# A change to a kernel

A Trainium2 kernel in raw Bass. Each change is traced through the code before it is run; then its result is given, and at the end why.

## The inputs

From the reference program:

~~~python
D_MODEL = 1024
BATCH = 1
SEQ = 256
DEPTH = 2
HEAD_DIM = 64
MLA_HEADS = 8
MLA_Q_RANK = 256
MLA_KV_RANK = 128
MLA_NOPE = 64
MLA_ROPE = 32
MLA_V = 64
DSA_HEADS = 4
IDX_HEADS = 8
IDX_DIM = 32
DSA_TOPK_MAX = 256
DIL_CONFIGS = ((128, 1), (512, 4), (2048, 16))
DIL_HEADS = 4
MIX_WIDTH = (MLA_HEADS + DSA_HEADS + DIL_HEADS) * HEAD_DIM
ROPE_THETA = 500000.0
ROT_HEAD_DIMS = HEAD_DIM // 4
ROT_IDX_DIMS = IDX_DIM // 4
Q_BLOCK = 128
N_GROUPS = 4
EXPERTS_PER_GROUP = 8
TOP_K_IN_GROUP = 2
EXPERT_HIDDEN = 256
DEEPNORM_ALPHA = (2.0 * DEPTH) ** 0.25
DEEPNORM_BETA = (8.0 * DEPTH) ** -0.25
LN_EPS = 1e-5
RMS_EPS = 1e-6
NEG_INF = -1e30
IN_SPLITS = (MLA_Q_RANK, MLA_KV_RANK, MLA_ROPE,
             DSA_HEADS * HEAD_DIM, HEAD_DIM, HEAD_DIM,
             IDX_HEADS * IDX_DIM, IDX_DIM, IDX_HEADS,
             3 * len(DIL_CONFIGS) * DIL_HEADS * HEAD_DIM)
IN_COLS = sum(IN_SPLITS)
GRID_W = 64
CTX_LEN = 256
N_MIXERS = 3
D_FF = 4 * D_MODEL
GLA_HEADS = 4
def setup_inputs(seed=0):
    out = dict(first_inputs(seed))
    for name, value in second_inputs(seed + 1).items():
        if name != "x":
            out[name + "_2"] = value
    return out
def setup_inputs(seed=0):
    import zlib
    import numpy as np
    out = dict(_drawn_inputs(seed))
    spreads = {}
    factors = {'mla_q_norm': 8.0,
     'mla_kv_norm': 8.0,
     'router_group_b': 8.0,
     'router_expert_b': 7.84,
     'gla_b_a2_2': 5.053,
     'gla_norm_2': 23.309,
     'ssd_conv_b_2': 8.0,
     'ssd_d_2': 8.0,
     'ssd_norm_2': 27.277}
    for name, (base, spread) in spreads.items():
        noise = np.random.default_rng([zlib.crc32(name.encode()), seed]).standard_normal(out[name].shape)
        drawn = base * np.exp(spread * noise) if base else spread * noise
        out[name] = __import__('jax').numpy.asarray(drawn.astype(out[name].dtype))
    for name, factor in factors.items():
        out[name] = (out[name] * factor).astype(out[name].dtype)
    return out
~~~

## The kernel

This version passes the check below. Parts that the changes do not touch are left out, as marked.

~~~python
import math
from contextlib import ExitStack
import numpy as np
import concourse.bass as bass
from concourse import mybir
F32 = mybir.dt.float32
F32R = mybir.dt.float32r
I32 = mybir.dt.int32
ALU = mybir.AluOpType
ACT = mybir.ActivationFunctionType
AX = mybir.AxisListType.X
P = 128
D = 1024
KT = D // P
SEQ = 256
TT = SEQ // P
DEPTH = 2
ALPHA = (2.0 * DEPTH) ** 0.25
LN_EPS, RMS_EPS = 1e-5, 1e-6
# ... lines 20 to 27 left out
CHUNK = 512
# ... lines 29 to 76 left out
def bc(ap, axis, n):
    v = ap.unsqueeze(axis)
    shape = list(v.shape)
    shape[axis] = n
    return v.broadcast_to(shape)
class Ring:
# ... lines 83 to 86 left out
    def plan(self, key, bank):
        self.at[key] = (bank, self.uses[bank])
        self.uses[bank] += 1
    def bank(self, key):
        return self.at[key][0]
    def claim(self, eng, key, l=0, step=0):
        b, i = self.at[key]
        eng.wait_ge(self.empty[b], l * self.uses[b] + (i + 1) + step)
    def filled(self, eng, key, l=0, step=0):
        b, i = self.at[key]
        eng.wait_ge(self.full[b], l * self.uses[b] + (i + 2) + step)
    def read(self, eng, key, l=0, step=0):
        b, i = self.at[key]
        eng.wait_ge(self.empty[b], l * self.uses[b] + (i + 2) + step)
    def fill_done(self, ins, key):
        ins.then_inc(self.full[self.at[key][0]], 1)
    def read_done(self, ins, key):
        ins.then_inc(self.empty[self.at[key][0]], 1)
def plan_block1(full, empty):
    r = Ring(full, empty)
    keys = []
# ... lines 108 to 156 left out
def block1(nc, io, c, XA, dram_ada):
    X = XA[:, 0:TT, :]
    with ExitStack() as ctx:
        place = [ctx]
        def sb(name, shape, dt=F32):
            return place[0].enter_context(nc.sbuf_tensor(name, shape, dt))
        def sem(name):
            return ctx.enter_context(nc.semaphore(name))
        ident, tab = c["ident"], c["tab"]
        bank = c["banks"]
# ... lines 167 to 171 left out
        MX = sb("MX", [P, 12, 4])
        SM = sb("SM", [P, 12, 4])
        ST = sb("ST", [P, 64])
# ... lines 175 to 250 left out
        sq_in, sq_out = sem("a_var"), sem("a_std")
# ... lines 252 to 302 left out
        def _(sp):
            for s in full + empty + used + [xs_free, xg_free, combined]:
                sp.sem_inc(s, 1)
            sp.sem_inc(start, 1)
            sp.dma_start(MASK[:], io["masks"]).then_inc(mask_in, 16)
            sp.dma_start(RC[:], io["route"]).then_inc(mask_in, 16)
            with sp.Fori(0, DEPTH, 1) as l:
                for n in range(NCH):
                    if n >= 2:
                        r.filled(sp, last_use[n - 2], l)
                    else:
                        sp.wait_ge((xs_free, xg_free)[n], l + 1)
                    for half in range(2):
                        src, dst = chunk_src(l, n, half)
                        sp.dma_start(dst, src).then_inc(w_in[n % 2], 16)
                sp.wait_ge(o_ready, l + 1)
                def load(q, k, ids, on):
                    sp.wait_ge(used[k], l * QUADS + (TURN_OF[q] + 1))
                    for part in range(1 if k == 2 and q >= MQ else 2):
                        if q < MQ:
                            g0, g1 = (2 * part, 2 * part + 2) if k == 2 else (0, 4)
                            src, dst = piece(k, part, l * NEXP + (4 * q + g0), g0, g1)
                            sp.dma_start(dst, src).then_inc(landed[k], 16)
                        else:
                            for g in range(4):
                                src, dst = piece(k, part, l * NEXP + ids[g], g, g + 1)
                                sp.dma_start(dst, src, cond=on[g]).then_inc(landed[k], 16)
                for k in range(3):
                    load(0, k, None, None)
                for a, o in STEPS_E:
                    ids = on = None
                    if o is not None:
                        if o == MQ:
                            sp.wait_ge(ids_rdy, l + 1)
# ... lines 337 to 350 left out
        def _(pool):
# ... lines 352 to 354 left out
            with pool.Fori(0, DEPTH, 1) as l:
# ... lines 356 to 362 left out
                pool.dma_start(GN[:, 0:QR].unsqueeze(1), io["mla_q_norm"][lay, :].partition_broadcast(P)).then_inc(consts_in, 16)
                pool.dma_start(GN[:, QR:QR + KVR].unsqueeze(1), io["mla_kv_norm"][lay, :].partition_broadcast(P)).then_inc(consts_in, 16)
# ... lines 365 to 369 left out
                pool.dma_start(RB[:, 0:GROUPS].unsqueeze(1), io["router_group_b"][lay, :].partition_broadcast(P)).then_inc(consts_in, 16)
                pool.dma_start(RB[:, GROUPS:].unsqueeze(1),
                               io["router_expert_b"].rearrange("l g e -> l (g e)")[lay, :].partition_broadcast(P)).then_inc(consts_in, 16)
                for n, name in enumerate(("ln1_g", "ln1_b")):
                    pool.dma_start(LN[:, n, :].unsqueeze(1), io[name][lay, :].partition_broadcast(P)).then_inc(ln_in, 16)
# ... lines 375 to 381 left out
                for s in range(2):
                    for a in range(2):
                        for b in range(2):
                            kind = 3 * a + b
                            pool.dma_start(c["acols"][:, lay, 2 * a + b, :, s],
                                           dram_ada.rearrange("l s (a k p) -> l s a p k", k=KT, p=P)[lay, s, kind].rearrange("o p k -> p o k"),
                                           allow_slow_non_contiguous=True).then_inc(acol_in, 16)
# ... lines 389 to 396 left out
                for n, name in enumerate(("ln2_g", "ln2_b")):
                    pool.dma_start(LN[:, n, :].unsqueeze(1), io[name][lay, :].partition_broadcast(P)).then_inc(ln_in, 16)
# ... lines 399 to 703 left out
        def _(act):
# ... lines 705 to 731 left out
            def deviation(l, nth, t):
                act.wait_ge(sq_in, 5 * l + 2 * nth + t + 1)
                c0 = t if nth else 1
                nc.scalar.activation(ST[:, 10 + c0:11 + c0], ST[:, 8 + c0:9 + c0], ACT.Sqrt).then_inc(sq_out, 1)
# ... lines 736 to 739 left out
            with act.Fori(0, DEPTH, 1) as l:
# ... lines 741 to 743 left out
                for n in range(N_IN):
# ... lines 745 to 748 left out
                    if n == 0:
                        act.wait_ge(sq_in, 5 * l + 2)
                        nc.scalar.activation(ST[:, 4:8], ST[:, 0:4], ACT.Sqrt).then_inc(sq_out, 1)
# ... lines 752 to 780 left out
                def weights_of(u):
                    n = (u % 2 + 1) * P
                    act.wait_ge(smax, l * 12 + (u + 1))
                    for h in range(4):
                        last = nc.scalar.activation(PR[:, u % 3, h, 0:n], PR[:, u % 3, h, 0:n], ACT.Exp,
                                                    bias=MX[:, u, h:h + 1], scale=1.0, accum_out=SM[:, u, h:h + 1])
# ... lines 787 to 809 left out
                def high_rows(l, t):
                    act.wait_ge(x_ready, 2 * TT * l + TT + t + 1)
                    nc.scalar.activation(XH[:, t], X[:, t, :].rearrange("p (n k) -> p k n", k=KT), ACT.Copy).then_inc(xh_done, 1)
# ... lines 813 to 835 left out
                def turned(q):
                    key = ("hT", q)
                    copy(l, key, H[q // MQ][:], bank[r.bank(key)][:, 0:2 * P].rearrange("p (f n) -> p f n", f=2))
# ... lines 839 to 861 left out
        def _(v):
# ... lines 863 to 888 left out
            def layer_norm(l, nth, t):
# ... lines 890 to 892 left out
                nc.vector.tensor_scalar(ST[:, 8 + t:9 + t], MV[:, t, 1:2], LN_EPS, None, ALU.add).then_inc(sq_in, 1)
# ... lines 894 to 896 left out
                v.wait_ge(sq_out, 5 * l + 2 * nth + t + 1)
# ... lines 898 to 994 left out
            nc.vector.memset(ST[:, 9:10], 1.0).then_inc(sq_in, 1)
            nc.vector.memset(ABIAS[:], 0.0).then_inc(abias_zero, 1)
            with v.Fori(0, DEPTH, 1) as l:
# ... lines 998 to 1004 left out
                nc.vector.tensor_scalar(ST[:, 0:4], ST[:, 0:4], RMS_EPS, None, ALU.add).then_inc(sq_in, 1)
                v.wait_ge(sq_out, 5 * l + 2)
# ... lines 1007 to 1061 left out
                for u in range(12):
# ... lines 1063 to 1080 left out
                    if u == 9:
# ... lines 1082 to 1085 left out
                        nc.vector.tensor_tensor(DW[:, 0], bc(DW[:, 2, :, 0, :], 2, 3),
                                                MX[:, 4:10, :].rearrange("p (g t) h -> p t g h", g=3), ALU.subtract).then_inc(dilm, 1)
# ... lines 1088 to 1143 left out
                nc.vector.tensor_tensor(RT[:, 1, :, 0:GROUPS], lg, bc(gmax, 2, GROUPS), ALU.subtract).then_inc(rexp_in, 1)
# ... lines 1145 to 1216 left out
def setup(nc, io, c, X):
    ident, snake, ramp, tab = c["ident"], c["snake"], c["ramp"], c["tab"]
    with ExitStack() as ctx:
        def sb(name, shape, dt=F32):
            return ctx.enter_context(nc.sbuf_tensor(name, shape, dt))
# ... lines 1222 to 1233 left out
        def _(sp):
            sp.dma_start(posi[:].unsqueeze(2), io["positions"].rearrange("b (t p) -> p t b", p=P), allow_slow_non_contiguous=True).then_inc(loaded, 16)
            sp.dma_start(freq[:], io["freqs"].partition_broadcast(P)).then_inc(loaded, 16)
            sp.dma_start(ramp[:], io["ramp"].partition_broadcast(P)).then_inc(loaded, 16)
            sp.dma_start(ident[:], io["ident"]).then_inc(loaded, 16)
            sp.dma_start(snake[:], io["snake"]).then_inc(loaded, 16)
            sp.dma_start(X[:], io["x"][0].rearrange("(t p) n -> p t n", p=P)).then_inc(loaded, 16)
            sp.dma_start(vecs[:, :, 0], io["c_2"][0].rearrange("(k p) -> p k", p=P), allow_slow_non_contiguous=True).then_inc(loaded, 16)
            sp.dma_start(vecs[:, :, 1], io["c_ctx_2"].rearrange("(k p) -> p k", p=P), allow_slow_non_contiguous=True).then_inc(loaded, 16)
            sp.wait_ge(loaded, 128)
# ... lines 1244 to 1277 left out
def constants(nc, ctx):
    def sb(name, shape):
        return ctx.enter_context(nc.sbuf_tensor(name, shape, F32))
# ... lines 1281 to 1284 left out
SLOTS = 2
NEGCLAMP = 43.0
GH, GK, GV, GR = 4, 128, 256, 16
# ... lines 1288 to 1296 left out
ADA = 6 * D
class Stage:
    def __init__(self, src, width, last):
        self.src, self.width, self.last = src, width, last
NB = 8
PIECES = 4
# ... lines 1303 to 1310 stand in the diff
        if b + 1 < NB:
            out += [("f1", b + 1, j) for j in range(4)]
        out += [("f2", b, n, kp) for n in range(2) for kp in range(2)]
    return out
def plan_block2(full, empty):
    r = Ring(full, empty)
    keys = []
    def turned(tag):
        return [("uT", tag, k) for k in range(KT)]
    def split(tag, nt):
        return [("uT", tag, s, j) for s in range(nt // 2) for j in range(4)]
    def plan_ffn(i):
        nt = 4 if i == 0 else 2
        sums = 0
        for kind, b, *rest in mlp_steps():
            if kind == "f1":
                r.plan(("f1", i, 4 * b + rest[0]), rest[0] % (2 if nt == 4 else 4))
            elif rest[1] == 1 and (nt == 4 or b == NB - 1):
                for t in range(nt):
                    r.plan(("f2", i, b, rest[0], t), 2 + sums % 6 if nt == 4 else 4 + sums)
                    sums += 1
    keys += split("m0", 4)
    keys += [("ga",)] + [("gl", h, z) for h in range(GH) for z in range(2)]
    keys += [("gq", h) for h in range(GH)] + [("gk", h) for h in range(GH)]
# ... lines 1335 to 1340 left out
    def head_out(h):
        return [("go", h, s) for s in range(2)]
    for n, k in enumerate(keys):
        r.plan(k, n % 8)
# ... lines 1345 to 1347 left out
    for (what, half), heads in zip((("gv", 0), ("gv", 1), ("gg", 0), ("gg", 1)), beside):
        for n, k in enumerate(along(what, half, range(4))):
            r.plan(k, 1 + n)
        for k in heads:
# ... lines 1352 to 1360 stand in the diff
        r.plan(("uT", "m1", s, j), b)
    keys = [("dt",), ("dtT",)]
    conv = []
# ... lines 1364 to 1370 left out
    keys += conv
    for n, k in enumerate(keys):
        r.plan(k, n % 8)
    def plan_group(g):
        r.plan(("cb", g), g % 2)
        r.plan(("ss", g), 2)
        r.plan(("sz", g), 3)
    plan_group(0)
    for g in range(SG_):
        r.plan(("yo", g), 4 + g % 2)
# ... lines 1381 to 1388 left out
    keys = [("sy", n, t) for n in range(2) for t in range(2)] + split("f1", 2)
# ... lines 1390 to 1396 left out
def plan_chunks(io):
# ... lines 1398 to 1403 left out
    def ffn(i):
        nt = 4 if i == 0 else 2
        for q, (kind, b, *rest) in enumerate(mlp_steps()):
            if q % 4 == 0:
                split = 64 * i + q + 4
# ... lines 1409 to 1441 left out
def block2(nc, io, c, XA, dram_cum, dram_ada):
    with ExitStack() as ctx:
        def sb(name, shape, dt=F32):
            return ctx.enter_context(nc.sbuf_tensor(name, shape, dt))
        def sem(name):
            return ctx.enter_context(nc.semaphore(name))
        ident, snake, bank = c["ident"], c["snake"], c["banks"]
        with ExitStack() as low:
            XLO = low.enter_context(nc.sbuf_tensor("XLO", [P, KT, 2 * SEQ], F32R))
            WLO = low.enter_context(nc.sbuf_tensor("WLO", [P, SLOTS, KT, CHUNK], F32R))
# ... lines 1452 to 1454 left out
        W = sb("W", [P, SLOTS, KT, CHUNK])
        MB = sb("MB", [P, 2, 2, D])
        LNP = sb("LNP", [P, 2, D])
        NEGM = sb("NEGM", [P, 2, P])
        YI = sb("YI", [P, 2, 256])
        NGC = sb("NGC", [P, 2 * KT])
        GCOL = sb("GCOL", [P, 3, 2, KT])
        FOLD = sb("FOLD", [P, KT, 2])
# ... lines 1463 to 1468 stand in the diff
        ARENA = 26624
        with ExitStack() as mlp:
            def ml(name, shape, dt=F32R):
                return mlp.enter_context(nc.sbuf_tensor(name, shape, dt))
# ... lines 1473 to 1480 left out
        with ExitStack() as conv:
            for name, n in (("ahead_of_XHI", 14336), ("XHI", 4096), ("ahead_of_PHI", 5120), ("PHI", 3072)):
                part = conv.enter_context(nc.sbuf_tensor(name, [P, n], F32R))
# ... lines 1484 to 1486 left out
        with ExitStack() as gla:
            for name, n in (("ahead_of_XHO", 16384), ("XHO", 4096)):
                part = gla.enter_context(nc.sbuf_tensor(name, [P, n], F32R))
            XHO = part[:].rearrange("p (k n) -> p k n", k=KT)
        A_ = sb("ARENA", [P, ARENA])
        cur = [0]
        def carve(n):
            a = cur[0]
            cur[0] += n
            assert cur[0] <= ARENA, cur[0]
            return A_[:, a:a + n]
        QD = carve(2048).rearrange("p (h n) -> p h n", h=GH)
        KD = carve(2048).rearrange("p (h n) -> p h n", h=GH)
        V = carve(4096).rearrange("p (t n) -> p t n", t=4)
        G = carve(4096).rearrange("p (t n) -> p t n", t=4)
        lg = carve(4096)
        LG = lg.rearrange("p (h z n) -> p h z n", h=GH, z=2)
        OT = lg.rearrange("p (h t n) -> p h t n", h=GH, t=4)
        HAT = carve(4096).rearrange("p (b z a n) -> p b z a n", b=2, z=2, a=2)
        KTOK = carve(2048).rearrange("p (b z c n) -> p b z c n", b=2, z=2, c=4)
        AM = carve(1024).rearrange("p (b n) -> p b n", b=2)
        S = carve(512).rearrange("p (z n) -> p z n", z=2)
# ... lines 1509 to 1515 stand in the diff
        def entering(h, s):
            if h % 2 == 0:
                return SRS[:, s]
# ... lines 1519 to 1521 left out
        BDL = carve(2048).rearrange("p (g n) -> p g n", g=SG_)
        CDL = carve(2048).rearrange("p (g n) -> p g n", g=SG_)
        XTOK = carve(8192).rearrange("p (t n) -> p t n", t=4)
        BTOK = carve(2048).rearrange("p (t g n) -> p t g n", t=2, g=SG_)
        SEGW = carve(4096).rearrange("p (b j h n) -> p b j h n", b=2, j=2, h=4)
        CBC = carve(4096).rearrange("p (b z h n) -> p b z h n", b=2, z=2, h=4)
        SEGD = carve(2048).rearrange("p (j z h n) -> p j z h n", j=2, z=2, h=4)
        SSB = carve(512)
        Z = carve(1024).rearrange("p (b t n) -> p b t n", b=2, t=2)
        CDS = A_[0:32, 21760:22272].rearrange("p (z n) -> p z n", z=2)
        DTL = A_[0:2 * SH, 21760:22272]
        XW = MB[:, :, 1, :].rearrange("p b (t n) -> p b t n", t=2)
# ... lines 1534 to 1537 left out
        CW = A_[:, o + 3088:o + 3280].rearrange("p (m k) -> p m k", k=6)
# ... lines 1539 to 1547 left out
        NCUM = sb("NCUM", [P, 2, 64])
# ... lines 1549 to 1555 left out
        landed = [sem(f"b_weights_landed{s}") for s in range(SLOTS)]
# ... lines 1557 to 1569 left out
        ssd_in = sem("b_ssd_small")
        ng_in = sem("b_norm_gain")
        gn_in = sem("b_gate_weights")
        gain_in = sem("b_gla_gain")
# ... lines 1574 to 1580 stand in the diff
        high_done = sem("b_x_high_part")
        dt_hi, dt_lo = sem("b_dt_weights_high"), sem("b_dt_weights_low")
        x_rdy = sem("b_x_ready")
        sq_in, sq_out = sem("b_var"), sem("b_std")
# ... lines 1585 to 1590 left out
        o_rdy = sem("b_gla_out")
# ... lines 1592 to 1605 left out
        go_hi = sem("b_gla_out_high_part")
# ... lines 1607 to 1666 left out
        def _(sp):
            for s in full + empty:
                sp.sem_inc(s, 1)
            sp.sem_inc(start, 1)
            for n, key in enumerate(order):
                if n >= SLOTS:
                    old = order[n - SLOTS]
                    if chunks[old].last is None:
                        sp.wait_ge(part_done, partial.index(old) + 1)
                    elif isinstance(chunks[old].last, int):
                        sp.wait_ge(lo_done, chunks[old].last)
                    else:
                        r.filled(sp, chunks[old].last)
                for half in range(2):
                    if key[0] == "f2":
                        dst = rows_view(n % SLOTS)[:, 2 * half:2 * half + 2, :]
                        src = chunks[key].src[:, 2 * half:2 * half + 2, :]
                    else:
# ... lines 1685 to 1690 stand in the diff
            pool.dma_start(GB2[:], io["gla_b_a2_2"][0].rearrange("z (h p) -> p (z h)", p=P), allow_slow_non_contiguous=True).then_inc(rows_in, 16)
            pool.dma_start(TRI, io["tri"]).then_inc(w2_in, 16)
            pool.dma_start(RST, io["restart"].partition_broadcast(P)).then_inc(w2_in, 16)
            pool.dma_start(NEGM[:], io["neg"]).then_inc(w2_in, 16)
            def ln_load(i, j):
                n = 2 * i + j
                if n:
# ... lines 1698 to 1709 stand in the diff
            pool.wait_ge(w2_zero, 1)
            for z in range(2):
# ... lines 1712 to 1726 stand in the diff
            ln_load(0, 0)
            ln_load(0, 1)
            r.filled(pool, ("f1", 0, 4 * NB - 1))
            for k in range(SCONV):
                pool.dma_start(CVR[k:k + 1, :], io["ssd_conv_w_2"][0, k:k + 1, :]).then_inc(conv_in, 16)
            pool.dma_start(CVR[5:6, :], io["ssd_conv_b_2"][0:1, :]).then_inc(conv_in, 16)
            pool.dma_start(DROW[:, 0, :], io["ssd_dt_bias_2"].rearrange("a z h -> a (z h)")[0, :].partition_broadcast(P)).then_inc(ssd_in, 16)
# ... lines 1734 to 1740 stand in the diff
            pool.dma_start(dram_cum.rearrange("z h n -> h z n"), CDS[:]).then_inc(cum_st, 16)
            pool.wait_ge(cum_st, 16)
            pool.wait_ge(xd_rdy, NX + 2 * SG_)
            r.filled(pool, ("xt", NX + SG_ - 1))
            for g in range(SG_):
# ... lines 1746 to 1748 left out
                for z in range(2):
                    pool.dma_start(CBC[:, g % 2, z], dram_cum[z, 4 * g:4 * g + 4, :].partition_broadcast(P)).then_inc(cbc_in[g % 2], 16)
            ln_load(1, 1)
        @block.tensor
        def _(pe):
            pe.wait_ge(start, 1)
            def weights(key):
                n = number[key]
                pe.wait_ge(landed[n % SLOTS], 32 * (n // SLOTS + 1))
                return W[:, n % SLOTS]
            def mm(key, cols, lhs, rhs, start=True, stop=True, rows=P):
                return nc.tensor.matmul(bank[r.bank(key)][0:rows, cols[0]:cols[1]], lhs, rhs, start=start, stop=stop)
            def turn(key, j, src):
# ... lines 1762 to 1769 stand in the diff
                        ready(k)
                    for t in range(nt):
                        if snaked and t < 2:
                            last = mm(key, (t * P, (t + 1) * P), src(t, k), snake[:])
                        else:
                            last = turn(key, t, src(t, k))
                    r.fill_done(last, key)
            def x_tile(t, k):
                return XA[:, t, k * P:(k + 1) * P]
            def turned_x(tag, nt, snaked, before):
                for s in range(nt // 2):
                    if before is not None:
                        pe.wait_ge(x_rdy, before + 2 * s + 2)
                    for j in range(4):
                        key = ("uT", tag, s, j)
                        r.claim(pe, key)
                        for k in (2 * j, 2 * j + 1):
                            for t in (2 * s, 2 * s + 1):
                                c = 2 * (k % 2) + t % 2
                                if snaked and t < 2:
# ... lines 1790 to 1793 left out
            def out_tile(t, k):
# ... lines 1795 to 1945 left out
            part("gg", 0, (0, 1))
            head_out(0)
            head_states(1)
            part("gg", 0, (2, 3))
            head_out(1)
            part("gg", 1, (0, 1))
            head_pre(2)
            part("gg", 1, (2,))
            head_pre(3)
            part("gg", 1, (3,))
            for t in range(4):
# ... lines 1957 to 1965 stand in the diff
            part("gy", 1, (3,), (0,))
            part("gy", 1, (3,), (1,))
            for t in (2, 3):
                part("gy", 1, range(4), (t,))
# ... lines 1970 to 1976 left out
            turned_x("m1", 4, True, X_LN[0])
            n = number[("dt",)] % SLOTS
# ... lines 1979 to 1981 left out
            for k in range(KT):
                if k % 2 == 0:
                    pe.wait_ge(x_low, 4 + k // 2 + 1)
                for z, (a, x) in enumerate(((PHI[:, 2], XHI), (PHI[:, 2], XLO), (WLO[:, n], XHI))):
# ... lines 1986 to 2120 left out
        def _(act):
# ... lines 2122 to 2125 left out
            def turned(tag, nt, lay, kind):
                for k in range(KT):
                    key = ("uT", tag, k)
                    b = bank[r.bank(key)]
                    r.filled(act, key)
                    if kind is None:
                        last = nc.scalar.activation(UT[:, k, 0:nt * P], b[:, 0:nt * P], ACT.Copy)
                    else:
                        for s in range(nt // 2):
                            last = nc.scalar.activation(UT[:, k, s * SEQ:(s + 1) * SEQ], b[:, s * SEQ:(s + 1) * SEQ], ACT.Identity,
                                                        bias=acols[:, lay, kind, k, s:s + 1], scale=acols[:, lay, kind + 1, k, s:s + 1])
                    r.read_done(last, key)
            def split(tag, s, lay, kind, high):
                for j in range(4):
                    key = ("uT", tag, s, j)
                    r.filled(act, key)
                    for k in (2 * j, 2 * j + 1):
                        last = nc.scalar.activation(high[:, k, s * SEQ:(s + 1) * SEQ], bank[r.bank(key)][:, (k % 2) * SEQ:(k % 2 + 1) * SEQ],
                                                    ACT.Identity, bias=acols[:, lay, kind, k, s:s + 1], scale=acols[:, lay, kind + 1, k, s:s + 1])
                    last.then_inc(high_done, 1)
            def high_parts(i, q0, q1):
                for q, (kind, b, *rest) in tuple(enumerate(STEPS_F))[q0:q1]:
                    if q % 4 == 0:
                        n = number[(kind, i, b)]
                        act.wait_ge(landed[n % SLOTS], 32 * (n // SLOTS + 1))
                    if q >= PIECES:
                        piece_used(act, i, q - PIECES)
                    nc.scalar.activation(piece_view(WPH, q), piece_src(i, q), ACT.Copy).then_inc(hi_done, 1)
            def std(n, a, b):
                act.wait_ge(sq_in, n)
                nc.scalar.activation(ST[:, 16 + a:16 + b], ST[:, a:b], ACT.Sqrt).then_inc(sq_out, 1)
            act.wait_ge(cols_rdy, 1)
            def high_piece(p):
                if p == 0 or gp_chunk(p) != gp_chunk(p - 1):
                    n = gp_chunk(p)
                    act.wait_ge(landed[n % SLOTS], 32 * (n // SLOTS + 1))
                if p >= 4:
                    gp_used(act, p - 4)
                nc.scalar.activation(gp_high(p), gp_raw(p), ACT.Copy).then_inc(g_hi, 1)
# ... lines 2165 to 2173 left out
            for h in range(GH):
                nc.scalar.activation(LSG[:, h, :], LSG[:, h, :], ACT.Ln, bias=1.0).then_inc(lsg_out, 1)
# ... lines 2176 to 2193 left out
            for h in range(GH):
                high_piece(4 + h)
                copy(("gq", h), QD[:, h, :], bank[r.bank(("gq", h))][:, :], scale=GK ** -0.5)
# ... lines 2197 to 2210 left out
            part("gv", 1, range(4))
            high_piece(20)
            key_turns(1)
            for p in (21, 22, 23):
# ... lines 2215 to 2233 stand in the diff
            act.wait_ge(folded, 1)
            for s in range(2):
                for t in (2 * s, 2 * s + 1):
                    std(SQ_LN[0] + t, t, t + 1)
                split("f0", s, 0, 2, UH)
            high_parts(0, PIECES, len(STEPS_F))
            copy(("cw",), CW, bank[r.bank(("cw",))][:, 0:192].rearrange("p (m k) -> p m k", k=6))
            std(SQ_LN[1], 0, 2)
            split("m1", 0, 1, 0, XHI)
            std(SQ_LN[1] + 1, 2, 4)
            n = number[("dt",)]
            act.wait_ge(landed[n % SLOTS], 32 * (n // SLOTS + 1))
            nc.scalar.activation(PHI[:, 2, :, 0:2 * SH], W[:, n % SLOTS, :, 0:2 * SH], ACT.Copy).then_inc(dt_hi, 1)
            split("m1", 1, 1, 0, XHI)
            def conv_high(m):
                n = number[("sc", m // 4)]
                if m % 4 == 0:
                    act.wait_ge(landed[n % SLOTS], 32 * (n // SLOTS + 1))
                if m >= 2:
                    r.filled(act, ("sc", m - 3) if m >= 3 else ("dt",))
                nc.scalar.activation(PHI[:, m % 3], W[:, n % SLOTS, :, (m % 4) * P:(m % 4 + 1) * P], ACT.Copy).then_inc(conv_hi, 1)
# ... lines 2255 to 2273 left out
            for m in range(NX + 2 * SG_ + 1):
# ... lines 2275 to 2282 left out
                if m >= 1:
# ... lines 2284 to 2288 left out
                    bias = CW[:, q, 5:6]
                    if q < NX:
                        nc.scalar.activation(XD[:, q % 2, :].rearrange("p (s n) -> p s n", s=2), acc, ACT.Silu, bias=bias).then_inc(xd_rdy, 1)
                    elif q < NX + SG_:
                        nc.scalar.activation(BDL[:, q - NX, :], acc[:, 0, :], ACT.Silu, bias=bias)
                        nc.scalar.activation(XD[:, q % 2, SEQ:2 * SEQ], acc[:, 1, :], ACT.Silu, bias=bias).then_inc(xd_rdy, 1)
                    else:
                        nc.scalar.activation(CDL[:, q - NX - SG_, :], acc[:, 0, :], ACT.Silu, bias=bias).then_inc(xd_rdy, 1)
# ... lines 2297 to 2310 left out
            def segments(g):
# ... lines 2312 to 2314 left out
                for jt in range(2):
                    it = 1 - jt
                    for h in range(4):
                        col = jt * SH + 4 * g + h
                        nc.scalar.activation(SEGW[:, g % 2, jt, h, it * P:(it + 1) * P], CBC[:, g % 2, jt, h, it * P:(it + 1) * P], ACT.Exp,
                                             bias=NCUM[:, jt, col:col + 1])
# ... lines 2321 to 2336 left out
            def turned_out(g):
# ... lines 2338 to 2340 left out
                for q in range(2):
                    k = 2 * g + q
                    last = nc.scalar.activation(XTOK[:, 2 + q, g * SEQ:(g + 1) * SEQ], b[:, q * SEQ:(q + 1) * SEQ], ACT.Copy,
                                                scale=NGC[:, k:k + 1])
# ... lines 2345 to 2366 left out
        def _(v):
# ... lines 2368 to 2371 left out
            def variances(t0, t1):
# ... lines 2373 to 2376 left out
                nc.vector.tensor_scalar(ST[:, t0:t1], MV[:, t0:t1, 1], LN_EPS, None, ALU.add).then_inc(sq_in, 1)
            def normalize(nsq, t0, t1):
                variances(t0, t1)
                v.wait_ge(sq_out, nsq)
                nc.vector.reciprocal(ST[:, 32 + t0:32 + t1], ST[:, 16 + t0:16 + t1])
                v.drain()
                for t in range(t0, t1):
                    nc.vector.tensor_scalar(XA[:, t, :], XA[:, t, :], MV[:, t, 0:1], ST[:, 32 + t:33 + t],
                                            ALU.subtract, ALU.mult).then_inc(x_rdy, 1)
# ... lines 2386 to 2390 left out
            def lows(tag, s, lay, kind, high, low, done, first):
                sl = slice(s * SEQ, (s + 1) * SEQ)
                for j in range(4):
                    key = ("uT", tag, s, j)
                    v.wait_ge(high_done, first + 4 * s + j + 1)
                    for k in (2 * j, 2 * j + 1):
                        nc.vector.tensor_scalar(UT[:, k, sl], bank[r.bank(key)][:, (k % 2) * SEQ:(k % 2 + 1) * SEQ],
                                                acols[:, lay, kind + 1, k, s:s + 1], acols[:, lay, kind, k, s:s + 1], ALU.mult, ALU.add)
                    v.drain().then_inc(r.empty[r.bank(key)], 1)
# ... lines 2400 to 2406 stand in the diff
                        key = (name, *args, n, t)
                        tmp = TMPR[:, (n * nt + t) % 2, :]
                        r.filled(v, key)
                        if scale is None:
                            last = nc.vector.tensor_tensor(tmp, bank[r.bank(key)][:, :], MB[:, a, t // 2, sl], ALU.mult)
                        else:
                            last = nc.vector.scalar_tensor_tensor(tmp, bank[r.bank(key)][:, :], scale(t), MB[:, a, t // 2, sl], ALU.mult, ALU.mult)
                        r.read_done(last, key)
# ... lines 2415 to 2421 left out
            def last_norm(nth, nsq, nt):
# ... lines 2423 to 2426 left out
                v.wait_ge(sq_out, nsq)
# ... lines 2428 to 2431 left out
            def low_part(i, q):
                v.wait_ge(hi_done, 64 * i + q + 1)
                nc.vector.tensor_tensor(piece_view(WPL, q), piece_src(i, q), piece_view(WPH, q).bitcast(F32),
                                        ALU.subtract).then_inc(lo_done, 1)
            def ffn(i, nt):
# ... lines 2437 to 2451 left out
                def sums(b, n):
# ... lines 2453 to 2455 left out
                    for t in range(nt):
                        key = ("f2", i, b, n, t)
                        r.filled(v, key)
                        r.read_done(nc.vector.tensor_tensor(TMPF[:, t % 2, :], bank[r.bank(key)][:, :], MB[:, 1, t // 2, sl], ALU.mult), key)
# ... lines 2460 to 2462 left out
                        if b == NB - 1:
                            stats(t, n)
                            if n == 1 and t % 2 == 1 and i == 0:
                                normalize(SQ_LN[1] + t // 2, t - 1, t + 1)
                for q, (kind, b, *rest) in enumerate(STEPS_F):
# ... lines 2468 to 2471 left out
                        if q == 1 + nt:
                            last.then_inc(gained, 1)
                    if kind == "f1":
# ... lines 2475 to 2480 stand in the diff
            for s in range(2):
                lows("m0", s, 0, 0, XHG, XLO, g_xlow, 0)
            v.wait_ge(w2_in, 48)
            v.wait_ge(rows_in, 16)
            def gate_logits(h):
                for z in range(2):
                    key = ("gl", h, z)
                    r.filled(v, key)
                    r.read_done(nc.vector.tensor_scalar(LG[:, h, z, :], bank[r.bank(key)][:, :], GB2[:, z * GH + h:z * GH + h + 1],
                                                        None, ALU.add), key)
            def gate_logs(h):
                v.wait_ge(lsg_out, h + 1)
                L = LG[:, h].rearrange("p z n -> p (z n)")
                return nc.vector.scalar_tensor_tensor(L, L, 0.0, LSG[:, h, :], ALU.min, ALU.subtract)
# ... lines 2495 to 2551 left out
            def states(h):
                for n in range(3):
# ... lines 2554 to 2566 left out
                    r.read_done(last, key)
# ... lines 2568 to 2574 left out
            def head_taken(h):
                for s in range(2):
                    key = ("go", h, s)
                    r.filled(v, key)
                    r.read_done(nc.vector.tensor_copy(OT[:, h, 2 * s:2 * s + 2, :],
                                                      bank[r.bank(key)][:, :].rearrange("p (j n) -> p j n", j=2)), key)
            def squares(h):
                for t in range(4):
                    if t % 2 == 0:
# ... lines 2584 to 2607 stand in the diff
            head_hats(1)
            attn_mask(0)
            states(0)
            attn_mask(1)
            head_taken(0)
            states(1)
            head_cums(2)
            squares(0)
            head_hats(2)
# ... lines 2617 to 2642 stand in the diff
                nc.vector.tensor_tensor(FOLD[:], scale, bc(GCOL[:, n, 1, :], 2, 2), ALU.mult)
                v.drain()
                nc.vector.tensor_tensor(shift, shift, FOLD[:], ALU.add)
                nc.vector.tensor_tensor(scale, scale, bc(GCOL[:, n, 0, :], 2, 2), ALU.mult)
                v.drain()
            v.drain().then_inc(folded, 1)
            def gy_between(n, t):
# ... lines 2650 to 2652 left out
                if n == 1 and t % 2 == 1:
                    lows("f0", t // 2, 0, 2, UH, UL, ul_done, 8)
            residual("gy", (), 4, 0, SQ_LN[0], None, gy_between)
            ffn(0, 4)
            lows("m1", 0, 1, 0, XHI, XLO, x_low, 16)
            n = number[("dt",)] % SLOTS
            v.wait_ge(dt_hi, 1)
            nc.vector.tensor_tensor(WLO[:, n, :, 0:2 * SH], W[:, n, :, 0:2 * SH], PHI[:, 2, :, 0:2 * SH].bitcast(F32),
                                    ALU.subtract).then_inc(dt_lo, 1)
# ... lines 2662 to 2665 left out
            def conv_low(m):
                w = (slice(None), number[("sc", m // 4)] % SLOTS, slice(None), slice((m % 4) * P, (m % 4 + 1) * P))
                v.wait_ge(conv_hi, m + 1)
                nc.vector.tensor_tensor(WLO[w], W[w], PHI[:, m % 3].bitcast(F32), ALU.subtract).then_inc(conv_lo, 1)
# ... lines 2670 to 2786 left out
            nc.vector.tensor_tensor(UT[:, :, 0:SEQ], XLO[:, :, 0:SEQ].bitcast(F32), XHI[:, :, 0:SEQ].bitcast(F32), ALU.add).then_inc(x_whole, 1)
# ... lines 2788 to 2802 left out
            v.drain().then_inc(sq_in, 1)
            v.wait_ge(sq_out, SQ_RMS)
# ... lines 2805 to 2822 left out
def hybrid_kernel(nc, io, out):
    with ExitStack() as ctx:
# ... lines 2825 to 2827 left out
        dram_ada = nc.dram_tensor("ada_rows", [DEPTH, 2, ADA], F32, kind="Internal").ap()
# ... lines 2829 to 2837 left out
        def _(sp):
            sp.dma_start(out[0].rearrange("(t p) n -> p t n", p=P), X).then_inc(stored, 16)
            sp.wait_ge(stored, 16)
# ... lines 2841 to 2846 left out
    arrays, io = {}, {}
# ... lines 2848 to 2850 left out
        io[name] = nc.dram_tensor(f"in_{name}", a.shape, _mybir.dt.from_np(a.dtype), kind="ExternalInput").ap()
# ... lines 2852 to 2855 left out
~~~

## The check

Each version is built for the chip and then run in the instruction-level simulator with its race detector on. The run must end, and the outputs must be finite and agree with the reference within bounds. A version can fail by a data race, a semaphore race, a deadlock, NaN or inf, wrong values, a read of memory that it has not written, or a refusal by the build. The simulator fills memory that was never written with NaN and refuses most reads of bytes that still belong to an earlier tile. The race detector takes semaphore waits and drains, with what follows from them, as order. Queue order serves between TensorE's matmuls and transposes, except in the row-tile case below; on another engine it does not order a compute instruction's write after an earlier compute instruction's read, whatever the distance. It also counts as data races, when nothing orders them, two engines on one PSUM bank and 32-partition quadrant, reads included; two matmuls from different row tiles of one tiling mode into one bank and quadrant; and two Pool instructions in which different Q7 cores both read or both write the same 16 partitions, the cores being counted from each operand's start partition. A wait on an engine's compute instruction covers its earlier compute instructions. Most reads of SBUF or PSUM bytes last written under another tensor's name are refused, padding included.

## Change 1, to the kernel above

~~~diff
--- before.py
+++ after.py
@@ -1303,8 +1303,8 @@
 CUM_AT = 8
 TINY = 1e-37
 X_LN = (4, 8, 10, 12)
-SQ_LN = (3, 7, 10, 12)
-SQ_RMS = 9
+SQ_LN = (2, 6, 9, 11)
+SQ_RMS = 8
 def mlp_steps():
     out = [("f1", 0, j) for j in range(4)]
     for b in range(NB):
@@ -1352,9 +1352,11 @@
             r.plan(k, (5, 6, 7, 0)[turn % 4])
             turn += 1
     keys = []
-    keys += turned("o0") + [("gy", n, t) for n in range(2) for t in range(4)] + split("f0", 4)
+    keys += turned("o0") + [("gy", n, t) for n in range(2) for t in range(4)]
     for n, k in enumerate(keys):
-        r.plan(k, n % 8)
+        r.plan(k, (1 + n) % 8)
+    for k, b in zip(split("f0", 4), (1, 2, 3, 4, 0, 5, 6, 7)):
+        r.plan(k, b)
     plan_ffn(0)
     r.plan(("cw",), 0)
     for (s, j), b in zip(((s, j) for s in range(2) for j in range(4)), (0, 1, 6, 7, 2, 3, 4, 5)):
@@ -1463,6 +1465,7 @@
         RMS = sb("RMS", [P, 2, SG_])
         acols = c["acols"]
         GB2 = sb("GB2", [P, 8])
+        REPS = sb("RMS_EPS_COLUMN", [P, 1])
         ST = sb("ST2", [P, 96])
         BN = sb("BN2", [P, 4, 2, 6])
         MV = sb("MV2", [P, 4, 2])
@@ -1509,7 +1512,7 @@
         TRI = carve(256).rearrange("p (z n) -> p z n", z=2)
         RST = carve(512)
         SRS = carve(1536).rearrange("p (s z n) -> p s z n", s=3, z=2)
-        GGAIN = carve(256)
+        GGAIN = carve(256)[:, 0:2]
         AT = A_[0:2 * GR, 20480:20992]
         WA2 = A_[0:2 * GR, 20992:22016].rearrange("p (z n) -> p z n", z=2)
         LSG = V.rearrange("p t n -> p (t n)").rearrange("p (h n) -> p h n", h=GH)
@@ -1574,7 +1577,8 @@
         cum_st = sem("b_cum_stored")
         cbc_in = [sem(f"b_cum_spread{s}") for s in range(2)]
         sums_in = sem("b_sum_matrices")
-        mb_in = sem("b_ada_gains")
+        mb_in, mb2_in = sem("b_ada_gains"), sem("b_ada_gains_second_layer")
+        hd_out = sem("b_head_std")
         cols_rdy = sem("b_ada_cols")
         gcol_in, folded = sem("b_ln_columns"), sem("b_ada_cols_folded")
         gained = sem("b_ln_gain_applied")
@@ -1685,6 +1689,10 @@
                         dst = W[:, n % SLOTS, 4 * half:4 * half + 4, 0:chunks[key].width]
                         src = chunks[key].src[:, 4 * half:4 * half + 4, :]
                     sp.dma_start(dst, src).then_inc(landed[n % SLOTS], 16)
+                if n >= SLOTS and old == ("gg", 1):
+                    for a in range(2):
+                        for s in range(2):
+                            sp.dma_start(MB[:, a, s, :], dram_ada[0, s, (2 + 3 * a) * D:(3 + 3 * a) * D].partition_broadcast(P)).then_inc(mb_in, 16)
         @block.gpsimd
         def _(pool):
             pool.wait_ge(start, 1)
@@ -1698,12 +1706,10 @@
                     pool.wait_ge(gained, n)
                 pool.dma_start(LNP[:, 0, :], io["ln_g_2"][i, j, :].partition_broadcast(P)).then_inc(ln_in, 16)
                 pool.dma_start(LNP[:, 1, :], io["ln_b_2"][i, j, :].partition_broadcast(P)).then_inc(ln_in, 16)
-            def gains_load(i):
-                if i:
-                    pool.wait_ge(x_rdy, X_LN[1])
+            def gains_load():
+                pool.wait_ge(x_rdy, X_LN[1])
                 for a in range(2):
-                    for s in range(2 if i == 0 else 1):
-                        pool.dma_start(MB[:, a, s, :], dram_ada[i, s, (2 + 3 * a) * D:(3 + 3 * a) * D].partition_broadcast(P)).then_inc(mb_in, 16)
+                    pool.dma_start(MB[:, a, 0, :], dram_ada[1, 0, (2 + 3 * a) * D:(3 + 3 * a) * D].partition_broadcast(P)).then_inc(mb2_in, 16)
             def low_piece(p):
                 pool.wait_ge(g_hi, p + 1)
                 nc.gpsimd.tensor_tensor(gp_low(p), gp_raw(p), gp_high(p).bitcast(F32), ALU.subtract).then_inc(g_lo, 1)
@@ -1712,15 +1718,13 @@
                 pool.dma_start(WA2[z * GR:(z + 1) * GR, z, :], io["gla_w_a2_2"][0, z]).then_inc(gn_in, 16)
             for p in range(4):
                 low_piece(p)
-            pool.dma_start(GGAIN, io["gla_norm_2"][0, :].partition_broadcast(P)).then_inc(gain_in, 16)
+            pool.dma_start(GGAIN, io["gla_norm_2"][0].rearrange("(k p) -> p k", p=P), allow_slow_non_contiguous=True).then_inc(gain_in, 16)
             for n in range(3):
                 for q, name in enumerate(("ln_g_2", "ln_b_2")):
                     pool.dma_start(GCOL[:, n, q, :], io[name][n // 2, n % 2].rearrange("(k p) -> p k", p=P),
                                    allow_slow_non_contiguous=True).then_inc(gcol_in, 16)
             for p in range(4, YP):
                 low_piece(p)
-            r.filled(pool, ("gg", 1, 3))
-            gains_load(0)
             for p in range(YP, len(GP)):
                 low_piece(p)
             r.filled(pool, ("gy", 1, 3))
@@ -1734,7 +1738,7 @@
             pool.dma_start(DROW[:, 1, :], io["ssd_a_log_2"].rearrange("a z h -> a (z h)")[0, :].partition_broadcast(P)).then_inc(ssd_in, 16)
             pool.dma_start(DROW[:, 2, 0:SH], io["ssd_d_2"][0, :].partition_broadcast(P)).then_inc(ssd_in, 16)
             pool.dma_start(NGC[:], io["ssd_norm_2"][0].rearrange("(k p) -> p k", p=P), allow_slow_non_contiguous=True).then_inc(ng_in, 16)
-            gains_load(1)
+            gains_load()
             pool.dma_start(SUMS, io["sums"]).then_inc(sums_in, 16)
             ln_load(1, 0)
             r.read(pool, ("cd",))
@@ -1762,8 +1766,8 @@
                 m = src.shape[1]
                 k = src.shape[0]
                 return nc.tensor.transpose(bank[r.bank(key)][0:m, j * P:j * P + k], src, ident[0:k, 0:k])
-            def turned(tag, src, nt, snaked, ready=None):
-                for k in range(KT):
+            def turned(tag, src, nt, snaked, ready=None, ks=range(KT)):
+                for k in ks:
                     key = ("uT", tag, k)
                     r.claim(pe, key)
                     if ready is not None:
@@ -1957,9 +1961,10 @@
                 r.read(pe, ("gv", 1, t))
             head_states(2)
             head_states(3)
+            turned("o0", out_tile, 4, True, lambda k: pe.wait_ge(o_rdy, 1), range(0, 4))
             head_out(2)
             head_out(3)
-            turned("o0", out_tile, 4, True, lambda k: pe.wait_ge(o_rdy, 1 if k < KT // 2 else 2))
+            turned("o0", out_tile, 4, True, lambda k: pe.wait_ge(o_rdy, k // 2), range(4, KT))
             await_turned("o0")
             part("gy", 0, range(4))
             part("gy", 1, (0, 1, 2), (0, 1))
@@ -2215,19 +2220,35 @@
                 high_piece(p)
             part("gg", 0, range(4))
             high_piece(24)
+            def out_high(k):
+                key = ("uT", "o0", k)
+                r.filled(act, key)
+                nc.scalar.activation(XHO[:, k, :], bank[r.bank(key)][:, :], ACT.Copy, scale=GGAIN[:, k % 2:k % 2 + 1]).then_inc(go_hi, 1)
+            def head_std(h):
+                for s in range(2):
+                    key = ("go", h, s)
+                    r.filled(act, key)
+                    for j in range(2):
+                        t = 2 * s + j
+                        nc.scalar.activation(OT[:, h, t, :], bank[r.bank(key)][:, j * GV:(j + 1) * GV], ACT.Square, scale=GV ** -0.5,
+                                             accum_out=ST[:, 4 * h + t:4 * h + t + 1])
+                act.drain()
+                nc.scalar.activation(ST[:, 16 + 4 * h:20 + 4 * h], ST[:, 4 * h:4 * h + 4], ACT.Sqrt, bias=REPS[:, 0:1]).then_inc(hd_out, 1)
             decays(2)
             decays(3)
+            std(1, 0, 8)
             key_turns(2)
             key_turns(3)
-            std(1, 0, 8)
             part("gg", 1, range(4))
+            act.wait_ge(gain_in, 16)
+            for k in range(0, 4):
+                out_high(k)
+            head_std(2)
             for p in range(YP, YP + 4):
                 high_piece(p)
-            std(2, 8, 16)
-            for k in range(KT):
-                key = ("uT", "o0", k)
-                r.filled(act, key)
-                nc.scalar.activation(XHO[:, k, :], bank[r.bank(key)][:, :], ACT.Copy).then_inc(go_hi, 1)
+            head_std(3)
+            for k in range(4, KT):
+                out_high(k)
             for p in range(YP + 4, len(GP)):
                 high_piece(p)
             high_parts(0, 0, PIECES)
@@ -2400,7 +2421,7 @@
                     nc.vector.tensor_tensor(low[:, 2 * j:2 * j + 2, sl], UT[:, 2 * j:2 * j + 2, sl], high[:, 2 * j:2 * j + 2, sl].bitcast(F32),
                                             ALU.subtract).then_inc(done, 1)
             def residual(name, args, nt, a, nsq, scale=None, between=None):
-                v.wait_ge(mb_in, 64 if name == "gy" else 96)
+                v.wait_ge(*((mb_in, 64) if name == "gy" else (mb2_in, 32)))
                 for n in range(2):
                     sl = slice(n * CHUNK, (n + 1) * CHUNK)
                     for t in range(nt):
@@ -2475,6 +2496,7 @@
                         hidden(b, rest[0])
                     elif rest[1] == 1:
                         sums(b, rest[0])
+            nc.vector.memset(REPS[:], RMS_EPS)
             nc.vector.memset(WA2, 0.0).then_inc(w2_zero, 1)
             nc.vector.tensor_scalar(acols[:, :, 1::2], acols[:, :, 1::2], 1.0, None, ALU.add).then_inc(cols_rdy, 1)
             v.drain()
@@ -2584,24 +2606,41 @@
                         v.drain()
                     nc.vector.tensor_tensor_reduce(KD[:, 1, (t % 2) * GV:(t % 2 + 1) * GV], OT[:, h, t, :], OT[:, h, t, :], 1.0 / GV, 0.0,
                                                    ALU.mult, ALU.add, ST[:, 4 * h + t:4 * h + t + 1])
-            def gains(n):
+            def variance():
+                v.drain()
+                nc.vector.tensor_scalar(ST[:, 0:8], ST[:, 0:8], RMS_EPS, None, ALU.add).then_inc(sq_in, 1)
+            def normed():
+                v.wait_ge(sq_out, 1)
+                nc.vector.reciprocal(ST[:, 16:24], ST[:, 16:24])
+                v.drain()
                 for t in range(4):
-                    r.read(v, ("gg", n, t))
-                for t in range(4):
-                    g = G[:, t, n * CHUNK:(n + 1) * CHUNK].rearrange("p (h n) -> p h n", h=2)
-                    nc.vector.tensor_tensor(g, g, bc(GGAIN, 1, 2), ALU.mult)
-            def variance(n):
-                v.drain()
-                nc.vector.tensor_scalar(ST[:, 8 * n:8 * n + 8], ST[:, 8 * n:8 * n + 8], RMS_EPS, None, ALU.add).then_inc(sq_in, 1)
-            def normed(n):
-                v.wait_ge(sq_out, n + 1)
-                nc.vector.reciprocal(ST[:, 16 + 8 * n:24 + 8 * n], ST[:, 16 + 8 * n:24 + 8 * n])
-                v.drain()
-                for h in (2 * n, 2 * n + 1):
+                    r.read(v, ("gg", 0, t))
+                for h in range(2):
                     for t in range(4):
                         nc.vector.scalar_tensor_tensor(OT[:, h, t, :], OT[:, h, t, :], ST[:, 16 + 4 * h + t:17 + 4 * h + t],
                                                        G[:, t, h * GV:(h + 1) * GV], ALU.mult, ALU.mult)
                 v.drain().then_inc(o_rdy, 1)
+            def normed_taken(h):
+                v.wait_ge(hd_out, h - 1)
+                nc.vector.reciprocal(ST[:, 16 + 4 * h:20 + 4 * h], ST[:, 16 + 4 * h:20 + 4 * h])
+                v.drain()
+                for t in range(4):
+                    r.read(v, ("gg", 1, t))
+                for s in range(2):
+                    key = ("go", h, s)
+                    r.filled(v, key)
+                    for j in range(2):
+                        t = 2 * s + j
+                        last = nc.vector.scalar_tensor_tensor(OT[:, h, t, :], bank[r.bank(key)][:, j * GV:(j + 1) * GV],
+                                                              ST[:, 16 + 4 * h + t:17 + 4 * h + t], G[:, t, h * GV:(h + 1) * GV],
+                                                              ALU.mult, ALU.mult)
+                    r.read_done(last, key)
+                v.drain().then_inc(o_rdy, 1)
+            def out_low(k):
+                key = ("uT", "o0", k)
+                v.wait_ge(go_hi, k + 1)
+                r.read_done(nc.vector.scalar_tensor_tensor(XLO[:, k, :], bank[r.bank(key)][:, :], GGAIN[:, k % 2:k % 2 + 1],
+                                                           XHO[:, k, :].bitcast(F32), ALU.mult, ALU.subtract), key)
             head_cums(0)
             head_cums(1)
             head_hats(0)
@@ -2617,26 +2656,20 @@
             head_taken(1)
             head_cums(3)
             squares(1)
-            variance(0)
+            variance()
             head_hats(3)
             attn_mask(2)
             attn_mask(3)
+            normed()
             states(2)
             states(3)
             v.wait_ge(gain_in, 16)
-            gains(0)
-            normed(0)
-            head_taken(2)
-            gains(1)
-            head_taken(3)
-            squares(2)
-            squares(3)
-            variance(1)
-            normed(1)
-            for k in range(KT):
-                key = ("uT", "o0", k)
-                v.wait_ge(go_hi, k + 1)
-                r.read_done(nc.vector.tensor_tensor(XLO[:, k, :], bank[r.bank(key)][:, :], XHO[:, k, :].bitcast(F32), ALU.subtract), key)
+            for k in range(0, 4):
+                out_low(k)
+            normed_taken(2)
+            normed_taken(3)
+            for k in range(4, KT):
+                out_low(k)
             v.wait_ge(gcol_in, 96)
             for lay, kind, n in ((0, 2, 0), (1, 0, 1), (1, 2, 2)):
                 shift, scale = acols[:, lay, kind], acols[:, lay, kind + 1]
~~~

### Trace

1. Hunks in order.
 - `SQ_LN`, `SQ_RMS` drop by one.
 - The bank plan for o0 and gy becomes `(1 + n) % 8`. The f0 banks become 1,2,3,4,0,5,6,7.
 - `REPS` [P,1] is new. `GGAIN` narrows to two columns.
 - `mb2_in` and `hd_out` are new semaphores.
 - The first four MB loads move to the SP queue. `gains_load` keeps the second-layer loads, and `GGAIN` is loaded as columns.
 - PE `turned` takes `ks`. Turns k 0..3 now stand before `head_out(2)`, and 4..7 stand after `head_out(3)`.
 - ACT gets `out_high` and `head_std`, and `std(1, 0, 8)` moves ahead of the key turns.
 - `residual` waits on the new semaphore for later calls.
 - DVE gets the REPS memset, a single `variance`/`normed`, `normed_taken` and `out_low`.

2. sq counts. DVE now makes one increment in `variance()`, so the LN stage starts at 2: 2..5 for four tiles, then 6 and 7, RMS 8, then 9 and 11. The constants (2, 6, 9, 11) and 8 agree with one removed increment.

3. Banks. o0 k=0..3 take 1..4 and k=4..7 take 5,6,7,0. The gg tiles use `1 + n`, so banks 1..4, and head keys use `(5, 6, 7, 0)`. PE issues gg 1, then o0 0..3, then go 2 and 3, then o0 4..7. Each bank therefore sees its keys in plan order. gy 0 takes 1..4 and gy 1 takes 5,6,7,0. f0 follows on 1,2,3,4,0,5,6,7, one use per bank. No ring count is upset.

4. MB loads. SP issues them after the reuse wait for `("gg", 1)`, where Pool formerly waited for `("gg", 1, 3)`. Four loads give 64, which is what gy awaits. Pool gives 2 × 16 = 32 on `mb2_in`, which matches. The `last` of that chunk is left out.

5. REPS. DVE writes it before `cols_rdy`, and ACT executes `act.wait_ge(cols_rdy, 1)` before any `head_std`. The Sqrt bias is a [P,1] SBUF operand, and the Trainium skill (ScalarE page) allows such a pointer bias. One column adds almost no space.

6. GGAIN. 256 values as `(k p) -> p k` give [128,2]. After the turn, o0 tile k holds head k//2 and value half k%2, so column `k % 2` is the right gain. ACT and DVE both wait for `gain_in` at 16. Gain before or after the turn gives the same product up to rounding.

7. Could `std(1, 0, 8)` before `key_turns(2)` deadlock? DVE reaches `variance()` after `head_taken(1)`, `head_cums(3)` and `squares(1)`. `head_out(1)` on PE precedes `head_pre(2)`, and ACT's gg 0 copies and `decays(3)` precede the std. Nothing printed before `variance()` needs the key turns of head 2. No cycle appears.

8. `head_std(2)`: Square with scale 1/16 over 256 columns gives the mean of squares into ST 8..11. After `act.drain()`, Sqrt writes ST 24..27 and raises `hd_out` to 1. DVE waits `h - 1` = 1, and 2 for head 3. ACT and DVE both read the go bank, but DVE's read stands behind `hd_out`, so there is no bank conflict. The OT rewrite by DVE is behind the same wait.

9. `o_rdy`: `normed` makes 1, `normed_taken(2)` 2 and `normed_taken(3)` 3. PE waits 1 for k 0..3, `k // 2` = 2 for k 4,5 and 3 for k 6,7. The values fit the head each tile reads. DVE's `out_low(0)` needs `out_high(0)`, which needs turn 0, which needs `o_rdy` 1 from the earlier `normed()`. This chain ends.

10. What do the bytes of XHO hold when `out_high(0..3)` runs? The carve offsets are QD 0, KD 2048, V 4096, G 8192, lg 12288, HAT 16384, KTOK 20480, AM 22528, S 23552, TRI 24064, RST 24320, SRS 24832, GGAIN 26368, end 26624. This equals ARENA. XHO comes after `("ahead_of_XHO", 16384)` in a stack closed before ARENA is placed, so it starts on the same base at column 16384 and runs to 20480. XHO is HAT, byte for byte. XHO k=0..3 covers 16384..18432, which is HAT `b = 0`, both z and both a.

11. Who holds HAT b=0 then? HAT has two buffers for four heads, so b=0 serves heads 0 and 2. `head_hats(2)` has run, and `head_out(2)` is still to come on PE. Before the change, all turns of o0, hence every XHO write, followed `head_out(3)`. Now PE issues turns 0..3, then `head_out(2)`, while ACT runs `r.filled(act, key)` and writes XHO[0..3]. That wait covers only the turn, so it orders the write after `head_pre(2)` and `head_states(3)`, not after `head_out(2)`.

12. Does `head_out(2)` read HAT[0]? Its body is left out. The evidence is indirect: `QD[:, h, :]` holds one 512-column query without direction, so the decayed query for two directions has room only in the `z, a` axes of HAT. The product with the entering state needs that query, and it lands in the go bank that `head_out` fills. The DVE order agrees: `head_hats(2)` stands after `head_taken(0)` in the printed list, and `head_hats(3)` after `head_taken(1)`, as a buffer kept until the output of its head would require. The read is therefore very likely.

13. Is there another order between them? `out_high(0)` follows `part("gg", 1, ...)`, `gain_in` and the fill of bank 1. None depends on `head_out(2)`. ACT's first wait on go 2 is in `head_std(2)`, after the four writes. So ACT's XHO[0..3] writes and PE's HAT[0] reads have no wait in either direction. ACT can begin XHO[0] while PE is still turning k=1..3, so the query may be overwritten as well.

14. Remaining: XHO[4..7], over HAT b=1, is written after turns 4..7, which follow `head_out(3)`. That half is ordered. XLO[0..3] follows the gg parts.

15. Ranking. The counts, banks, gain layout and semaphores close. The open one is XHO[0..3] over HAT[0] ahead of `head_out(2)`: a write and a read of the same SBUF bytes with nothing between them. A refusal for bytes last written under another name, or wrong head-2 output, would be the further face of the same fault. The forecast is a data race, with some doubt because the body of `head_out` is not printed.

Verdict before the run: it fails with a data race (chance of passing: 17 in 100).

### Result

The version failed with a data race.

~~~text
RaceCondition: Single-core race (core 0)
READ(ARENA) without proper synchronization with prior op WRITE(XHO) which is Activation instruction #515, but this READ is only synchronized with Activation instructions through #514.
Prior Instruction I-12513 : ACT Activation wait:S[b_full1]>=9 out=[dt.float32r@XHO_set:[[4096, 128], [1, 512]]] in=[dt.float32@bank1_set:[[512, 128], [1, 512]], 0, dt.float32@ARENA_set+26368:[[26624, 128], [1, 1]], 0] func=ActivationFunctionType.Copy  update:S[b_gla_out_high_part]++1
Current Instruction I-7368 :  PE Matmult out=[dt.float32@bank5_set:[[512, 128], [1, 256]]] in=[dt.float32@ARENA_set+25344:[[26624, 128], [1, 256]], dt.float32@ARENA_set+16384:[[26624, 128], [1, 128]]] start_tensor_calc=False stop_tensor_calc=False tile_size=(128, 128) tile_position=(0, 0) 
~~~

## Trying a fix

Steps 10 to 13 found it: ACT's `out_high` writes XHO while PE's bank5 matmul of `head_out(2)` reads ARENA column 16384, which is `HAT` buffer 0. The repair must put that read before the fills ACT awaits; moving turns 0..3 behind `head_out(2)` does so.

~~~diff
--- before.py
+++ after.py
@@ -1962,6 +1962,6 @@
             head_states(2)
             head_states(3)
+            head_out(2)
             turned("o0", out_tile, 4, True, lambda k: pe.wait_ge(o_rdy, 1), range(0, 4))
-            head_out(2)
             head_out(3)
             turned("o0", out_tile, 4, True, lambda k: pe.wait_ge(o_rdy, k // 2), range(4, KT))
~~~

ACT's wait for each turn's fill now covers `head_out(2)`, so `XHO[0..3]` follows its reads. `head_out(3)` likely reads only `HAT` buffer 1, which is overwritten after turns 4..7. Banks 1..4 and the head banks keep their key order, and `states(2)` precedes `out_low(0)` on DVE, so no new cycle appears. The remaining risk is a second fault in left-out bodies or elsewhere in this wide change. Chance of passing: 80 in 100.

The patched version passed the check.

The pass confirms that putting `head_out(2)` ahead of turns 0..3 is enough in the simulator; the patched version was not run on a chip. It cures the fault, since the fill that ACT awaits now comes after those reads. It gives up having turns 0..3, and the `out_high` writes they feed, start ahead of `head_out(2)`; PE still issues those turns ahead of `head_out(3)`. That the named matmul belongs to `head_out(2)` was stated outright, though that body is left out; the pass, with only the place of that call changed, bears it out. The try's "must" was too strict if it meant the fills of the turns alone: a further wait on ACT, before `out_high(0)`, for the fills of both `("go", 2, s)` keys would also put the writes after the reads that feed them, but it was not run.

## Why change 1 failed

A wait on a PE fill covers PE's earlier instructions, not those it issues later; that is the check's rule on waits. Before the change, all o0 turns stood behind `head_out(3)`, so each `r.filled` on a turn put the XHO write after the reads of both `HAT` halves.

A chip could be harmed too: the Trainium skill's architecture page calls unsynchronised access by two engines to the same memory a real hazard, and here the stationary operand can be overwritten by XHO values.

The trace in hindsight. The forecast was right, and for the right cause. Steps 10, 11 and 13 decided it, and they hold. Step 12 was an inference, as it said, because the body of `head_out` is left out; the ARENA operand in the message bears out that `HAT[0]` is read there. The recount gives the same HAT start, GGAIN start and end as step 10. Step 7 relied on left-out bodies of `head_hats` and `key_turns`. The patched version keeps those calls, the bank plan, the counts and the gain columns, so in the simulator they neither deadlock nor give wrong values. The names refusal offered in step 15 was not what came first.

To carry over. When a change lets a buffer be written earlier and that buffer is laid over another tensor's bytes, compute the overlap in columns and find, for each part of it, the wait or chain of waits that puts the write after the last read of the old contents. A wait on the PSUM fill that feeds the write does not cover reads that PE issues later.
